# A change to a kernel

A Trainium2 kernel in raw Bass. Each change is traced through the code before it is run; then its result is given, and at the end why.

## The inputs

From the reference program:

~~~python
D_MODEL = 1024
BATCH = 1
SEQ = 512
DEPTH = 1
DEC_BATCH = 8
DEC_SEQ = 1
PAST_LEN = 4096
PAGE_SIZE = 128
CHUNK = 128
A_HEADS = 8
A_HEAD_DIM = D_MODEL // A_HEADS
A_WIDTH = A_HEADS * A_HEAD_DIM
B_HEAD_DIM = 64
B_HEADS = D_MODEL // B_HEAD_DIM
B_WIDTH = B_HEADS * B_HEAD_DIM
W_LORA = 64
A_LORA = 64
G_LORA = 128
SHIFT_WIDTH = 3 * B_WIDTH + W_LORA + A_LORA + G_LORA
OFF_U = 0
OFF_V = A_WIDTH
OFF_SHIFT = 2 * A_WIDTH
OFF_GATE_A = OFF_SHIFT + SHIFT_WIDTH
OFF_GATE_B = OFF_GATE_A + D_MODEL
IN_COLS = OFF_GATE_B + D_MODEL
N_GROUPS = 4
EXPERTS_PER_GROUP = 8
N_EXPERTS = N_GROUPS * EXPERTS_PER_GROUP
TOP_K = 2
D_EXPERT = 256
RMS_EPS = 1e-6
LN_EPS = 1e-5
GN_EPS = 64e-5
kernel_name = 'hybrid_sgu_rwkv7_hmoe_step'
~~~

The reference program's inputs, by name, type and shape:

~~~text
x_prompt: float32 [1, 512, 1024]
x_sample: float32 [8, 1, 1024]
state_wkv: float32 [1, 8, 16, 64, 64]
state_shift: float32 [1, 8, 3328]
norm_mix_w: float32 [1, 1024]
w_in: float32 [1, 1024, 7424]
sgu_ln_w: float32 [1, 8, 128]
sgu_ln_b: float32 [1, 8, 128]
sgu_w_s: float32 [1, 8, 128, 128]
sgu_b: float32 [1, 8, 128]
rwkv_mu: float32 [1, 3328]
w_lora_up: float32 [1, 64, 1024]
w_bias: float32 [1, 1024]
a_lora_up: float32 [1, 64, 1024]
a_bias: float32 [1, 1024]
g_lora_up: float32 [1, 128, 1024]
k_k: float32 [1, 1024]
k_a: float32 [1, 1024]
r_k: float32 [1, 16, 64]
lnx_w: float32 [1, 16, 64]
lnx_b: float32 [1, 16, 64]
proj_a: float32 [1, 1024, 1024]
proj_b: float32 [1, 1024, 1024]
w_out: float32 [1, 1024, 1024]
norm_ffn_w: float32 [1, 1024]
router_group: float32 [1, 1024, 4]
router_group_bias: float32 [1, 4]
router_expert: float32 [1, 1024, 32]
router_expert_bias: float32 [1, 32]
moe_w_gate: float32 [1, 32, 1024, 256]
moe_w_up: float32 [1, 32, 1024, 256]
moe_w_down: float32 [1, 32, 256, 1024]
norm_final_w: float32 [1024]
~~~

## The kernel

This version passes the check below. Parts that the changes do not touch are left out, as marked.

~~~python
import math
from contextlib import ExitStack
import concourse.bass as bass
from concourse import mybir
F32 = mybir.dt.float32
I32 = mybir.dt.int32
ALU = mybir.AluOpType
ACT = mybir.ActivationFunctionType
AX = mybir.AxisListType
P = 128
D = 1024
NK = D // P
# ... lines 13 to 15 left out
TH = T // 2
NT = TP // P
HD = 64
NP = D // P
CH = 64
NC = TP // CH
G = 2
GP = NP // G
LEVELS = (2, 4, 8, 16, 32)
# ... lines 25 to 31 left out
NG = 4
# ... lines 33 to 46 left out
    def __init__(self, eng, sem, base=0):
        self.eng, self.sem, self.n, self.base = eng, sem, 0, base
# ... lines 49 to 64 left out
        step.did(eng.scalar_tensor_tensor(out=t, in0=t, scalar=-0.5, in1=x, op0=ALU.mult, op1=ALU.mult))
        step.wait()
        step.did(eng.scalar_tensor_tensor(out=y, in0=t, scalar=1.5, in1=y, op0=ALU.add, op1=ALU.mult))
# ... lines 68 to 73 left out
    start, rows = VEC[name]
    return m.vecs[:, start:start + rows]
def open_phase(nc):
    ctx, sems = ExitStack(), []
    def sem(name):
        sems.append(nc.alloc_semaphore(name))
        return sems[-1]
    def close():
        nc.clear_and_free_semaphores(sems)
        nc.all_engine_barrier()
    ctx.callback(close)
    return ctx, (lambda n, s, d=F32: ctx.enter_context(nc.sbuf_tensor(n, s, d))), \
        (lambda n, s, d=F32: ctx.enter_context(nc.psum_tensor(n, s, d))), sem
def constants(eng, m, step, s_ident, wide):
    def select(view, op, base, pattern, cm, fill):
        step.wait()
        step.did(eng.affine_select(out=view, in_=view, compare_op=op, fill=fill, base=base,
                                   pattern=pattern, channel_multiplier=cm))
# ... lines 92 to 105 left out
        rows = m.causal[HD * half:HD * (half + 1), :]
# ... lines 107 to 117 left out
    for half in range(2):
        own = slice(HD * half, HD * (half + 1))
# ... lines 120 to 126 left out
    step.did(eng.scalar_tensor_tensor(out=out, in0=diff[:, :], scalar=mu, in1=cols[:, 1:T + 1],
                                      op0=ALU.mult, op1=ALU.add))
    step.wait()
def first_rows(eng, m, pair, own, sem):
    other = slice(HD, P) if own.start == 0 else slice(0, HD)
    which = own.start // HD
    first = m.cum[own, pair, 0:CH]
    then = m.cum[own, pair, 1:CH + 1]
    eng.tensor_tensor(m.bk[own, pair, own], m.br[own, pair, 0:CH], m.pi[own, pair, :], ALU.mult).then_inc(sem, 1)
# ... lines 136 to 141 stand in the diff
            last = eng.matmul(out[:, h, 0:TH], weights[:, k, :], xT[:, k, h * TH:(h + 1) * TH],
                              start=(k == 0), stop=(k == NK - 1))
    return last
def w_cols(w_in, at):
    return w_in[0, :, at].rearrange("(k p) c -> p k c", p=P)
def phase_inputs(nc, m, a):
    ctx, sb, ps, sem = open_phase(nc)
    with ctx:
# ... lines 150 to 165 left out
        rows = m.k_flat[:, 0:P]
        shift_rows = m.k_flat[0:SHIFT_ROWS, P:3 * P].rearrange("r (n c) -> r n c", n=2)
        wide = m.k_flat[:, 3 * P:(4 + len(LEVELS)) * P].rearrange("p (n c) -> p n c", c=P)
        lora_w = m.v_flat[:, 0:2 * NK * P].rearrange("p (n k c) -> p n k c", n=2, c=P)
        ws = m.v_flat[:, 2 * NK * P:(2 * NK + NP) * P].rearrange("p (h s) -> p h s", s=P)
# ... lines 171 to 179 stand in the diff
        (s_step, s_proj, s_cols, s_zw, s_za, s_tw, s_ta, s_ss, s_bo, s_ss_read, s_bo_read, s_kk, s_kk2,
         s_rkk, s_r_used, s_k_used, s_v_used, s_lw_used, s_rate_used, s_ln, s_rn) = \
            (sem("r_" + n) for n in names)
        used = [s_r_used, s_k_used, s_v_used]
        lo, hi = slice(0, HD), slice(HD, P)
        psx = [psp[0][:, 0], psp[0][:, 1], psp[1][:, 0], psp[1][:, 1]]
        psl = [psz, pss]
        psv, pst, psw, ps0 = pss[:, 0], pss[:, 1], psp[0], psz[:, 0, TH:TH + NP]
        s_x = [sem(f"t_x{j}") for j in range(NT + 1)]
        s_vec, s_sq, s_ms, s_rstd, s_scaled, s_xt, s_xe, s_zero, s_table, s_vt, s_ve, s_shift, s_ident, s_const = \
            (sem("t_" + n) for n in ("vec", "sq", "ms", "rstd", "scaled", "xt", "xe", "zero", "table", "vt", "ve", "shift",
                                     "ident", "const"))
        s_scaled_late = sem("t_scaled_late")
        s_pi, s_ex, s_norm_used, s_first = (sem("f_" + n) for n in ("pi", "ex", "norm_used", "first"))
        turn_order = (0, 1, NT, 2, 3)
        s_lora = sem("l_in")
        s_lora_w = [sem("l_w0"), sem("l_w1")]
        s_lp, s_le, s_lstep, s_xs, s_lt = (sem("l_" + n) for n in ("p", "e", "step", "xs", "t"))
        s_ws, s_wm, s_wt, s_we = (sem("w_" + n) for n in ("ws", "wm", "t", "e"))
        def load_vec(eng, name):
            start, n = VEC[name]
            eng.dma_start(rows[start:start + n, :], m.flat[name].rearrange("(r c) -> r c", c=P)).then_inc(s_vec, 16)
        block = ctx.enter_context(nc.Block())
        @block.gpsimd
        def _(eng):
# ... lines 205 to 211 left out
            for pair in range(NP):
                eng.wait_ge(s_ex, pair + 1)
                eng.wait_ge(s_norm_used, pair + 2)
                if pair < NP - 1:
                    first_rows(eng, m, pair, lo, s_first)
                first_rows(eng, m, pair, hi, s_first)
        @block.sync
        def _(eng):
# ... lines 220 to 224 left out
            for n in range(2):
                at = OFF_SHIFT + 3 * D + n * P
                eng.dma_start(lora_w[:, n], w_cols(a["w_in"], slice(at, at + P))).then_inc(s_lora_w[n], 16)
            eng.dma_start(ws[:, :, :], a["sgu_w_s"][0].rearrange("h t s -> t h s")).then_inc(s_ws, 16)
            def load(slot, pair):
                for j in range(3):
                    eng.dma_start(w[:, slot, j], w_cols(a["w_in"], bass.ds(pair * P + (OFF_SHIFT + j * D), P)))\
                       .then_inc(s_w[slot], 16)
                eng.dma_start(lw[0:HD, slot, :], a["w_lora_up"][0, :, bass.ds(pair * P, P)]).then_inc(s_w[slot], 16)
                eng.dma_start(lw[HD:P, slot, :], a["a_lora_up"][0, :, bass.ds(pair * P, P)]).then_inc(s_w[slot], 16)
# ... lines 235 to 241 left out
        def _(eng):
# ... lines 243 to 258 left out
            eng.transpose(psv[:, 0:NVEC], rows[0:NVEC, :], m.ident[0:NVEC, 0:NVEC]).then_inc(s_vt, 1)
# ... lines 260 to 284 left out
            for i in range(NP // 2):
                for h in range(2):
                    def proj(j):
                        n = 3 * h + j
                        eng.wait_ge(s_cols, i * 6 + (n + 1))
                        project(eng, psp[n % 2], w[:, h, j], m.xT).then_inc(s_proj, 1)
                    def low_rank():
                        eng.wait_ge(s_bo_read, i * 2 + h + 1)
                        eng.wait_ge(s_ss_read, i * 2 + h + 1)
                        eng.wait_ge(s_lora, 2)
                        for half in range(2):
                            at = slice(half * TH, (half + 1) * TH)
                            zw = eng.matmul(psz[:, half, 0:TH], lw[lo, h, :], m.lora_in[lo, at], start=True, stop=True)
                            za = eng.matmul(pss[:, half, 0:TH], lw[hi, h, :], m.lora_in[hi, at], start=True, stop=True)
                        zw.then_inc(s_zw, 1)
                        za.then_inc(s_za, 1)
                    def head_sums():
# ... lines 302 to 305 left out
                        for half in range(2):
                            at = slice(half * TH, (half + 1) * TH)
                            for own, other in ((lo, hi), (hi, lo)):
                                ss = eng.matmul(pss[own, half, 0:TH], m.ones[own, 0:HD], kk2[own, at], start=True, stop=True)
                                bo = eng.matmul(psz[own, half, 0:TH], m.ones[other, 0:HD], rkk[other, at], start=True, stop=True)
                        ss.then_inc(s_ss, 1)
                        bo.then_inc(s_bo, 1)
                    eng.wait_ge(s_w[h], i * 80 + 80)
                    proj(0)
                    low_rank()
# ... lines 316 to 321 stand in the diff
            eng.wait_ge(s_zero, 1)
            eng.activation(half[:, :], ms[:, :], ACT.Square).then_inc(s_table, 1)
            for name in VEC_NAMES[0:NVEC_ACT]:
                load_vec(eng, name)
            eng.dma_start(shift_rows[:, :, :], a["state_shift"][0].rearrange("t (c p) -> (t c) p", p=P)
# ... lines 327 to 336 left out
            for j in range(2, NT):
                eng.activation(x_tile[j], x_tile[j], ACT.Copy, scale=rstd[:, j:j + 1]).then_inc(s_scaled_late, 1)
            for n in range(2):
                eng.wait_ge(s_lp, n + 1)
                eng.activation(split(xcols[:, n, 1:T + 1]), halves(psl[n]), ACT.Copy).then_inc(s_le, 1)
                eng.wait_ge(s_xs, n + 1)
                if n == 0:
                    eng.activation(m.lora_in[0:HD, :], xs[0:HD, 0, :], ACT.Tanh).then_inc(s_lora, 1)
                    eng.activation(m.lora_in[HD:P, :], xs[HD:P, 0, :], ACT.Copy).then_inc(s_lora, 1)
                else:
                    eng.activation(m.gate_in[:, :], xs[:, 1, :], ACT.Tanh, scale=0.5).then_inc(s_lt, 1)
            with eng.Fori(0, NP // 2) as i:
                for h in range(2):
                    def copy_cols(j):
                        eng.wait_ge(s_proj, i * 6 + (3 * h + j + 1))
                        eng.wait_ge(used[j], i * 2 + h + 1)
                        eng.activation(split(cols[j][:, 1:T + 1]), halves(psp[(3 * h + j) % 2]), ACT.Copy).then_inc(s_cols, 1)
# ... lines 354 to 360 left out
                    half_tanh(ta, pss, s_za, s_rate_used, 1, s_ta)
                    copy_cols(1)
                    eng.wait_ge(s_kk, i * 2 + h + 1)
                    eng.wait_ge(s_norm_used, i * 2 + h + 1)
# ... lines 365 to 367 left out
                    eng.wait_ge(s_ss_read, i * 2 + h + 2)
# ... lines 369 to 371 left out
                    pair = bass.ds(i * 2 + h, 1)
                    eng.activation(m.pi[:, pair, :], m.cum[:, pair, 1:CH + 1], ACT.Exp, scale=-1.0).then_inc(s_pi, 1)
                    eng.wait_ge(s_pi, i * 2 + h + 1)
                    eng.activation(m.cum[:, pair, 0:CH + 1], m.cum[:, pair, 0:CH + 1], ACT.Exp).then_inc(s_ex, 1)
        @block.vector
        def _(eng):
            def root(first, last):
                at = slice(first, last)
                eng.wait_ge(s_sq, NT + 1 if first else last + 1)
                eng.tensor_scalar(ms[:, at], ms[:, at], 1.0 / D, RMS_EPS, ALU.mult, ALU.add).then_inc(s_ms, 1)
                eng.wait_ge(s_ms, 2 if first else 1)
                rsqrt(eng, Steps(eng, s_rstd, RSQRT_STEPS if first else 0), rstd[:, at], ms[:, at], half[:, at])
# ... lines 384 to 396 left out
            eng.tensor_copy(m.vecs[:, :], psv[:, 0:NVEC]).then_inc(s_ve, 1)
# ... lines 398 to 436 left out
            first = step.n
            for s in used + [s_lw_used, s_rate_used, s_ss_read, s_bo_read, s_norm_used]:
                eng.sem_inc(s, 1)
            with eng.Fori(0, NP // 2) as i:
                body = Steps(eng, s_step, i * RKV_STEPS + first)
                for h in range(2):
                    pair = i * 2 + h
                    def at(t):
                        return t[:, bass.ds(pair, 1), :].rearrange("p a t -> p (a t)")
                    def col(name, add=0):
                        return m.vecs[:, bass.ds(pair + (VEC[name][0] + add), 1)]
                    def shifted(j, out):
                        eng.wait_ge(s_cols, i * 6 + (3 * h + j + 3))
                        prev = m.shift_prev[:, bass.ds(pair + j * NP, 1), :].rearrange("p a t -> p (a t)")
                        shift_mix(eng, body, m, cols[j], out, out, col("rwkv_mu", j * NP), prev)
                        last = m.shift_last[:, :, bass.ds(pair + j * NP, 1)].rearrange("p t a -> p (t a)")
                        eng.tensor_copy(last, cols[j][:, TP:T + 1]).then_inc(used[j], 1)
                    shifted(0, at(m.r))
                    eng.wait_ge(s_tw, pair + 1)
# ... lines 456 to 458 left out
                    eng.tensor_scalar(m.lw_sample[:, bass.ds(pair, 1), :].rearrange("p a t -> p (a t)"), tw[:, TP:T],
# ... lines 460 to 463 left out
                    eng.wait_ge(s_ta, pair + 1)
                    body.did(eng.tensor_scalar(rate[:, :], ta[:, :], -1.0, m.half_bias[:, 2, bass.ds(pair, 1)], ALU.add, ALU.mult))
# ... lines 466 to 470 left out
                    for own, other in ((lo, hi), (hi, lo)):
                        last = eng.scalar_tensor_tensor(out=rkk[other, :], in0=at(m.r)[own], scalar=col("r_k")[own],
                                                        in1=at(m.k)[own], op0=ALU.mult, op1=ALU.mult)
                    last.then_inc(s_rkk, 1)
                    eng.wait_ge(s_kk, pair + 1)
                    eng.scalar_tensor_tensor(out=at(m.br), in0=ta[:, :], scalar=1.0, in1=at(m.kk), op0=ALU.add, op1=ALU.mult)\
                       .then_inc(s_rate_used, 1)
                    eng.wait_ge(s_ss, pair + 1)
                    eng.tensor_scalar(split(norm[:, :]), halves(pss), 1e-24, None, ALU.max).then_inc(s_ss_read, 1)
                    shifted(2, at(m.v))
                    eng.wait_ge(s_bo, pair + 1)
                    eng.tensor_tensor(split(at(m.bonus)), halves(psz), split(at(m.v)), ALU.mult).then_inc(s_bo_read, 1)
                    eng.wait_ge(s_rn, pair + 1)
                    body.did(eng.scalar_tensor_tensor(out=at(m.kk), in0=at(m.kk), scalar=-1.0, in1=norm[:, :],
                                                      op0=ALU.mult, op1=ALU.mult))
                    eng.wait_ge(s_rate_used, pair + 2)
                    eng.scalar_tensor_tensor(out=at(m.br), in0=at(m.br), scalar=0.5, in1=norm[:, :],
                                             op0=ALU.mult, op1=ALU.mult).then_inc(s_norm_used, 1)
                assert body.n == RKV_STEPS, body.n
            eng.wait_ge(s_ex, NP)
            eng.wait_ge(s_norm_used, NP + 1)
            first_rows(eng, m, NP - 1, lo, s_first)
def load_uv(eng, m, a, slot, h):
    for n, off in enumerate((OFF_V, 0)):
        eng.dma_start(m.w_uv[:, slot, n], w_cols(a["w_in"], slice(h * P + off, h * P + off + P))).then_inc(m.s_uv[slot], 16)
def phase_chunks(nc, m, a):
    ctx, sb, ps, sem = open_phase(nc)
    with ctx:
        pi, L, bk = m.pi, m.L, m.bk
        bkt = sb("ck_bkt", [P, NP, P])
        wv = sb("ck_wv", [P, NP, 2, HD])
# ... lines 502 to 504 left out
        Z = sb("ck_Z", [P, NP, CH])
        V = sb("ck_V", [P, NP, CH])
        rh = sb("ck_rh", [P, NP, HD])
        st = sb("ck_st", [P, NP, HD])
# ... lines 509 to 515 stand in the diff
        def pair_sems(name):
            return [sem(f"k_{name}{g}") for g in range(G)]
        s_eo, s_tb, s_zt, s_w, s_x, s_z, s_rhs, s_u, s_y, s_s = \
            (pair_sems(n) for n in ("eo", "tb", "zt", "w", "x", "z", "rhs", "u", "y", "s"))
        s_mb, s_lk, s_nb, s_bkt, s_v_e, s_x1, s_z1, s_w_e, s_x_e, s_z_e, s_rh_e, s_u_e, s_y_e, s_st, s_s0 = \
            (pair_sems(n) for n in ("mb", "lk", "nb", "bkt", "v_e", "x1", "z1", "w_e", "x_e", "z_e", "rh_e", "u_e",
                                    "y_e", "st", "s0"))
        NL = len(LEVELS)
        block = ctx.enter_context(nc.Block())
        def grp(g):
            return slice(g * GP, (g + 1) * GP)
        def b4(ap):
            return ap[:, 0:GP * P].rearrange("p (n c) -> p n c", c=P)
        def b64(ap, at=0):
            return ap[:, at:at + GP * HD].rearrange("p (n c) -> p n c", c=HD)
        lo, hi = slice(0, HD), slice(HD, P)
        def heads(g):
            for n in range(GP):
                for own, other in ((lo, hi), (hi, lo)):
                    yield n, g * GP + n, own, other
        def tokens(c):
            return slice(c * CH, (c + 1) * CH)
        def running(c, first, last):
            return m.cum[:, :, c * (CH + 1) + first:c * (CH + 1) + last]
        def a_rows(eng, c, rows, which):
            eng.tensor_tensor(L[rows, :, which, 0:CH], m.kk[rows, :, tokens(c)], running(c, 0, CH)[rows], ALU.mult)\
               .then_inc(s_ar, 1)
        def r_rows(eng, c, rows, which):
            eng.tensor_tensor(L[rows, :, which, CH:P], m.r[rows, :, tokens(c)], running(c, 1, CH + 1)[rows], ALU.mult)\
               .then_inc(s_ar, 1)
        def b_k_rows(eng, c, rows):
            at = tokens(c)
            others = hi if rows == lo else lo
            eng.tensor_tensor(bk[rows, :, rows], m.br[rows, :, at], pi[rows, :, :], ALU.mult).then_inc(s_bk, 1)
            eng.tensor_tensor(bk[rows, :, others], m.k[rows, :, at], pi[rows, :, :], ALU.mult).then_inc(s_bk, 1)
        @block.tensor
# ... lines 552 to 569 stand in the diff
                eng.wait_ge(s_mb[g], c + 1)
                for n, p, own, other in heads(g):
                    last = eng.matmul(b64(bank[g][0])[own, n, :], X[own, p, :], m.ident[own, own], start=True, stop=True)
                last.then_inc(s_zt[g], 1)
            def turn_bk_v(c, g):
                b = bank[g]
                if c:
                    eng.wait_ge(s_st[g], c)
                    eng.wait_ge(s_y_e[g], c)
                elif g == 1:
                    eng.wait_ge(s_sh_e, 1)
                    eng.wait_ge(s_sv_e, 1)
                for n in range(GP):
                    p = g * GP + n
                    eng.transpose(b4(b[2])[:, n, :], bk[:, p, :], m.ident[:, :])
                for n, p, own, other in heads(g):
                    last = eng.matmul(b64(b[3])[other, n, :], m.v[own, p, tokens(c)], m.ident[own, own], start=True, stop=True)
                last.then_inc(s_tb[g], 1)
            def level(c, lv):
                for g in range(G):
# ... lines 590 to 592 left out
                    else:
                        eng.wait_ge(s_z_e[g], c * (NL - 1) + lv)
                    for n, p, own, other in heads(g):
                        last = eng.matmul(b64(bank[g][1])[other if lv else own, n, :], nb[own, p, :], Z[own, p, :],
                                          start=True, stop=True)
                    last.then_inc(s_w[g], 1)
                for g in range(G):
                    if lv == 0:
                        eng.wait_ge(s_bkt[g], c + 1)
                        eng.wait_ge(s_v_e[g], c * 2 + 2)
                    else:
                        eng.wait_ge(s_x_e[g], c * NL + lv)
                    eng.wait_ge(s_w_e[g], c * NL + lv + 1)
                    for n, p, own, other in heads(g):
                        at = other if lv else own
                        if lv < NL - 1:
                            new_z = eng.matmul(b64(bank[g][2])[own, n, :], X[at, p, :], V[at, p, :], start=True, stop=True)
                        new_x = eng.matmul(b64(bank[g][3])[other, n, :], V[at, p, :], X[at, p, :], start=True, stop=True)
                    if lv < NL - 1:
                        new_z.then_inc(s_z[g], 1)
                    new_x.then_inc(s_x[g], 1)
            def old_state(c, g):
                b = bank[g]
                eng.wait_ge(s_s0[g], c * 2 + 2)
                for n in range(GP):
                    p = g * GP + n
                    eng.matmul(b64(b[0])[hi, n, :], L[:, p, 0, 0:CH], wv[:, p, 0, :], start=True, stop=True)
                    eng.matmul(b64(b[0])[lo, n, :], L[:, p, 1, 0:CH], wv[:, p, 1, :], start=True, stop=True)
                for n in range(GP):
                    p = g * GP + n
                    eng.matmul(b64(b[0], GP * HD)[lo, n, :], wv[:, p, 0, :], L[:, p, 0, CH:P], start=True, stop=True)
                    last = eng.matmul(b64(b[0], GP * HD)[hi, n, :], wv[:, p, 1, :], L[:, p, 1, CH:P], start=True, stop=True)
                last.then_inc(s_rhs[g], 1)
            def corrected(c, g):
                eng.wait_ge(s_rh_e[g], c * 2 + 2)
                eng.wait_ge(s_x_e[g], c * NL + NL)
                for n, p, own, other in heads(g):
                    last = eng.matmul(b64(bank[g][2])[own, n, :], X[other, p, :], rh[other, p, :], start=True, stop=True)
                last.then_inc(s_u[g], 1)
            def new_state(c, g):
                b = bank[g]
                eng.wait_ge(s_u_e[g], c * 2 + 2)
                for n in range(GP):
                    p = g * GP + n
                    eng.matmul(b64(b[2])[lo, n, :], bkt[:, p, 0:HD], wv[:, p, 0, :], start=True, stop=True)
                    last = eng.matmul(b64(b[2])[hi, n, :], bkt[:, p, HD:P], wv[:, p, 1, :], start=True, stop=True)
                last.then_inc(s_s[g], 1)
                mb = mbs[c % 2]
                for n in range(GP):
                    p = g * GP + n
# ... lines 643 to 654 stand in the diff
                    last = eng.matmul(bank[1][3][rows, n * HD:(n + 1) * HD],
# ... lines 656 to 668 stand in the diff
                for g in range(G):
                    old_state(c, g)
                for lv in range(2, NL):
                    level(c, lv)
                if c + 1 < NC:
                    scores(c + 1, 0)
                for g in range(G):
                    corrected(c, g)
                if c + 1 < NC:
                    scores(c + 1, 1)
                for g in range(G):
                    new_state(c, g)
            for g in range(G):
                eng.wait_ge(s_st[g], NC)
                for n in range(GP):
                    last = eng.transpose(b4(bank[g][2])[0:HD, n, :], st[:, g * GP + n, :], m.ident[:, :])
                last.then_inc(s_fin, 1)
            eng.wait_ge(m.s_uv[0], 32)
            project(eng, m.psv, m.w_uv[:, 0, 0], m.xT).then_inc(m.s_v0, 1)
        @block.scalar
        def _(eng):
            def exponentials(c):
                if c > 1:
                    eng.wait_ge(s_bk, c * 4 - 4)
                eng.activation(pi[:, :, :], running(c, 1, CH + 1), ACT.Exp, scale=-1.0).then_inc(s_pi, 1)
                eng.wait_ge(s_pi, c)
                eng.activation(running(c, 0, CH + 1), running(c, 0, CH + 1), ACT.Exp).then_inc(s_px, 1)
            eng.activation(V[:, 1, :].rearrange("p (b n) -> p b n", b=TS), m.lw_sample[:, :, :].rearrange("p n b -> p b n"),
                           ACT.Exp).then_inc(s_lw, 1)
            for n, t in ((0, m.r), (2, m.k), (3, m.v), (4, m.kk), (5, m.br)):
                eng.activation(V[:, n, :].rearrange("p (b n) -> p b n", b=TS), t[:, :, TP:T].rearrange("p n b -> p b n"),
                               ACT.Copy).then_inc(s_lw, 1)
# ... lines 701 to 706 stand in the diff
            def first_z(c):
# ... lines 708 to 732 stand in the diff
                            eng.wait_ge(s_z[g], c * (NL - 1) + lv + 1)
                            eng.activation(Z[:, grp(g), :], b64(bank[g][2]), ACT.Copy).then_inc(s_z_e[g], 1)
                    for g in range(G):
                        eng.wait_ge(s_x[g], c * NL + lv + 1)
                        eng.activation(X[:, grp(g), :], b64(bank[g][3]), ACT.Copy).then_inc(s_x_e[g], 1)
                    if lv == 0 and c + 1 < NC:
                        exponentials(c + 1)
                    if lv == 1:
                        for g in range(G):
                            eng.wait_ge(s_rhs[g], c + 1)
                            eng.activation(rh[:, grp(g), :], b64(bank[g][0]), ACT.Copy).then_inc(s_rh_e[g], 1)
                            eng.activation(m.r[:, grp(g), tokens(c)], b64(bank[g][0], GP * HD), ACT.Copy).then_inc(s_rh_e[g], 1)
                for g in range(G):
                    eng.wait_ge(s_u[g], c + 1)
                    eng.activation(wv[lo, grp(g), 0, :], b64(bank[g][2])[lo], ACT.Copy).then_inc(s_u_e[g], 1)
            for g in range(G):
                eng.wait_ge(s_fin, g + 1)
                eng.activation(sto[:, grp(g), :], b4(bank[g][2])[0:HD], ACT.Copy).then_inc(s_sto, 1)
# ... lines 751 to 763 stand in the diff
                eng.tensor_copy(wv[hi, grp(g), 1, :], b64(bank[g][2])[hi]).then_inc(s_u_e[g], 1)
            def new_state(c, g):
                eng.wait_ge(s_s[g], c + 1)
                if c:
                    eng.wait_ge(s_s0[g], c * 2 + 2)
                step.did(eng.tensor_tensor(st[:, grp(g), :], b64(bank[g][2]), st[:, grp(g), :], ALU.add))
                step.wait()
                eng.tensor_tensor(st[:, grp(g), :], st[:, grp(g), :],
                                  running(c, CH, CH + 1)[:, grp(g), :].to_broadcast([P, GP, HD]), ALU.mult).then_inc(s_st[g], 1)
                y = m.r[:, grp(g), tokens(c)]
                eng.wait_ge(s_y[g], c + 1)
                eng.wait_ge(s_rh_e[g], c * 2 + 2)
                eng.tensor_tensor(y, b64(bank[g][3]), y, ALU.add).then_inc(s_y_e[g], 1)
            for g in range(G):
                masked_n(0, g)
            for g in range(G):
                masked_k(0, g, hi, 0)
                masked_k(0, g, lo, 1)
            eng.wait_ge(s_zero, 2)
            for c in range(NC):
                eng.wait_ge(s_tb[0], c + 1)
                eng.tensor_copy(wv[hi, grp(0), 0, :], b64(bank[0][3])[hi]).then_inc(s_v_e[0], 1)
                eng.tensor_copy(wv[lo, grp(0), 1, :], b64(bank[0][3])[lo]).then_inc(s_v_e[0], 1)
                for lv in range(NL):
                    if lv == 0 and c == 0:
                        eng.wait_ge(s_sv, 1)
                    for g in range(G):
                        eng.wait_ge(s_w[g], c * NL + lv + 1)
                        eng.tensor_tensor(V[:, grp(g), :], b64(bank[g][1]),
                                          m.levels[:, lv + 1, :].unsqueeze(1).to_broadcast([P, GP, CH]), ALU.mult)\
                           .then_inc(s_w_e[g], 1)
                    if lv == 2 and c + 1 < NC:
# ... lines 796 to 798 left out
                        a_rows(eng, c + 1, lo, 0)
                    if lv == 3 and c + 1 < NC:
                        r_rows(eng, c + 1, lo, 0)
                if c + 1 < NC:
                    masked_n(c + 1, 0)
                    masked_k(c + 1, 0, hi, 0)
                for g in range(G):
                    corrected(c, g)
                if c + 1 < NC:
                    masked_k(c + 1, 0, lo, 1)
                    masked_n(c + 1, 1)
                for g in range(G):
                    new_state(c, g)
                if c + 1 < NC:
                    masked_k(c + 1, 1, hi, 0)
                    masked_k(c + 1, 1, lo, 1)
        @block.gpsimd
        def _(eng):
            def with_diagonal(c, g):
                eng.wait_ge(s_mb[g], c + 1)
                eng.tensor_tensor(nb[:, grp(g), :], mbs[c % 2][:, grp(g), 0:CH],
                                  m.ident2[:, :].unsqueeze(1).to_broadcast([P, GP, CH]), ALU.add).then_inc(s_nb[g], 1)
# ... lines 821 to 823 left out
                eng.tensor_tensor(X[:, grp(g), :], nb[:, grp(g), :],
                                  m.levels[:, 0, :].unsqueeze(1).to_broadcast([P, GP, CH]), ALU.mult).then_inc(s_x1[g], 1)
            eng.memset(st[:, :, :], 0.0).then_inc(s_zero, 1)
            eng.memset(wv[:, :, :, :], 0.0).then_inc(s_zero, 1)
            eng.wait_ge(s_zero, 2)
            for g in range(G):
                eng.sem_inc(s_s0[g], 2)
            for g in range(G):
                with_diagonal(0, g)
            for c in range(NC - 1):
                eng.wait_ge(s_pi, c + 1)
                eng.wait_ge(s_tb[0], c + 1)
                eng.wait_ge(s_tb[1], c + 1)
                for rows in (lo, hi):
# ... lines 838 to 841 left out
                a_rows(eng, c + 1, hi, 1)
                r_rows(eng, c + 1, hi, 1)
                for g in range(G):
                    with_diagonal(c + 1, g)
                eng.wait_ge(s_x1[1], c + 2)
                for g in range(G):
                    eng.wait_ge(s_st[g], c + 1)
                    eng.wait_ge(s_y[g], c + 1)
                    eng.tensor_copy(wv[hi, grp(g), 1, :], st[hi, grp(g), :]).then_inc(s_s0[g], 1)
        @block.sync
        def _(eng):
# ... lines 853 to 860 left out
            eng.wait_ge(s_sto, G)
# ... lines 862 to 864 left out
def phase_gating(nc, m, a):
    ctx, sb, ps, sem = open_phase(nc)
    with ctx:
# ... lines 868 to 882 left out
        psv = m.psv
        psu = ps("uv_psu", [P, 2, 512])
        pst = ps("uv_pst", [P, 512])
        psx = ps("uv_psx", [P, 512])
        psw = ps("uv_psw", [P, 512])
        pss = ps("uv_pss", [P, 512])
# ... lines 889 to 891 left out
        block = ctx.enter_context(nc.Block())
# ... lines 893 to 910 left out
        def _(eng):
            def v_columns(h):
                eng.wait_ge(m.s_uv[h % 2], (h // 2) * 32 + 32)
                eng.wait_ge(s_gv, h + 1)
                project(eng, psv, w[:, h % 2, 0], m.xT).then_inc(s_pv, 1)
# ... lines 916 to 924 left out
            def spatial(h):
                eng.wait_ge(s_vn, h + 1)
                eng.wait_ge(s_ya, h + 1)
                for c in range(NT):
                    eng.matmul(pss[:, c * P:(c + 1) * P], vn[:, c, :], m.wst[:, h, :], start=True, stop=True)
                eng.transpose(psw[:, 0:TS], vn[0:TS, NT, :], m.ident[0:TS, 0:TS]).then_inc(s_sp, 1)
            def first_gate(half):
                for k in range(NK):
                    last = eng.matmul(psv[:, half, 0:TH], m.w_merge[:, 0, 0, k, :], m.xT[:, k, half * TH:(half + 1) * TH],
# ... lines 934 to 948 left out
        def _(eng):
            eng.sem_inc(s_gv, 1)
            eng.sem_inc(s_gu, 1)
            def gelu_v(h):
# ... lines 953 to 956 left out
                eng.activation(split(gv[:, :]), halves(psv), ACT.Gelu_apprx_tanh).then_inc(s_gv, 1)
# ... lines 958 to 965 left out
        def _(eng):
# ... lines 967 to 971 left out
            with eng.Fori(0, NP // 2) as i:
                body = Steps(eng, s_step, i * GATING_STEPS)
                for x in range(2):
# ... lines 975 to 1010 left out
                    body.did(eng.tensor_tensor(gate[:, 0:TP].rearrange("p (c t) -> p c t", t=P),
                                               pss[:, :].rearrange("p (c t) -> p c t", t=P),
# ... lines 1013 to 1020 left out
def load_merge(eng, m, a, n):
    c = slice(n % NP * P, n % NP * P + P)
    gate, proj = (OFF_GA, "proj_a") if n < NP else (OFF_GB, "proj_b")
    eng.dma_start(m.w_merge[:, n % 4, 0], w_cols(a["w_in"], slice(gate + c.start, gate + c.stop))).then_inc(m.s_merge[n % 4], 16)
    eng.dma_start(m.w_merge[:, n % 4, 1], w_cols(a[proj], c)).then_inc(m.s_merge[n % 4], 16)
def phase_merge(nc, m, a):
    ctx, sb, ps, sem = open_phase(nc)
    with ctx:
# ... lines 1029 to 1043 left out
        psg = m.psv
        psp = ps("mg_psp", [P, 2, 512])
        psl = m.psA
        psn = [ps(f"mg_psn{n}", [P, 512]) for n in range(2)]
# ... lines 1048 to 1058 left out
        lo, hi = slice(0, HD), slice(HD, P)
        block = ctx.enter_context(nc.Block())
# ... lines 1061 to 1065 left out
        def _(eng):
            eng.dma_start(gl[:, :], a["g_lora_up"][0]).then_inc(s_gl, 16)
            eng.dma_start(m.gf[:, :], a["norm_ffn_w"].partition_broadcast(P).rearrange("p l d -> p (l d)")).then_inc(m.s_rt, 16)
            for name, cols in (("group", slice(0, NG)), ("expert", slice(NG, NG + NE))):
# ... lines 1070 to 1086 left out
        def _(eng):
# ... lines 1088 to 1093 left out
            for n in range(2 * NP):
# ... lines 1095 to 1106 left out
                if n == 5:
                    eng.wait_ge(s_ys, 1)
                    for rows in (lo, hi):
# ... lines 1110 to 1120 left out
                project(eng, psp, w[:, n % 4, 1], m.ya if n < NP else m.r).then_inc(s_pp, 1)
# ... lines 1122 to 1137 left out
        def _(eng):
            for n in range(2 * NP):
# ... lines 1140 to 1150 left out
                for p in pairs(n):
                    eng.wait_ge(s_l, p + 1)
                    eng.activation(split(og[:, p, :]), halves(psl), ACT.Copy).then_inc(s_og, 1)
# ... lines 1154 to 1169 left out
        def _(eng):
# ... lines 1171 to 1201 left out
            for n in range(2 * NP):
# ... lines 1203 to 1228 left out
                if n < NP:
                    eng.tensor_tensor(split(m.mg[:, n, :]), halves(psp), split(g[:, :]), ALU.mult).then_inc(s_mg, 1)
                else:
                    eng.tensor_tensor(split(t[:, :]), halves(psp), split(g[:, :]), ALU.mult).then_inc(s_mg, 1)
# ... lines 1233 to 1267 left out
def phase_tail(nc, m, a):
    ctx, sb, ps, sem = open_phase(nc)
    NTT = NT + 1
    NL = NG + NE
    with ctx:
# ... lines 1273 to 1283 left out
        logits = sb("ro_logits", [P, NTT, NL])
# ... lines 1285 to 1314 left out
        psB = m.psv
        psT = ps("tl_psT", [P, 2, 512])
        psC = ps("tl_psC", [P, 2, 512])
# ... lines 1318 to 1355 left out
        (s_w, s_o, s_os, s_lo, s_x2, s_sq, s_ms, s_xn, s_t1, s_t2, s_ts, s_te, s_te2, s_tes, s_r, s_lg, s_rts, s_zero,
         s_step) = (sem("o_" + n) for n in ("w", "o", "os", "lo", "x2", "sq", "ms", "xn", "t1", "t2", "ts", "te", "te2",
# ... lines 1358 to 1367 left out
        s_fx, s_diag, s_fp, s_fs, s_fsq, s_fo, s_out = \
            (sem("f_" + n) for n in ("x", "diag", "p", "s", "sq", "o", "out"))
# ... lines 1370 to 1374 left out
        halves_of = (slice(0, CAP), slice(CAP, P))
        final = (NT, 0, 1, 2, 3)
        code = ctx.enter_context(nc.Block())
# ... lines 1378 to 1439 left out
        def _(eng):
# ... lines 1441 to 1447 left out
            for t in (oh, rk, top, logits, member, pg):
                eng.memset(t[tuple([slice(None)] * len(t.shape))], 0.0).then_inc(s_io, 1)
# ... lines 1450 to 1491 left out
        def _(eng):
# ... lines 1493 to 1527 left out
            def scores(j):
                if j < NT:
                    eng.wait_ge(s_te, j + 1)
                    eng.wait_ge(s_te2, j + 1)
                else:
                    eng.wait_ge(s_tes, 1)
                for k in range(NK):
                    last = eng.matmul(psr[0:size[j], j * NL:(j + 1) * NL], xnT[:, j % 2, k, :] if j < NT else xnTs[:, k, :],
                                      m.rt[:, k, :], start=(k == 0), stop=(k == NK - 1))
                return last
# ... lines 1538 to 1565 left out
            scores(0)
            scores(NT).then_inc(s_r, 1)
# ... lines 1568 to 1571 left out
            scores(1)
# ... lines 1573 to 1576 left out
            scores(2).then_inc(s_r, 1)
# ... lines 1578 to 1588 left out
            scores(3).then_inc(s_r, 1)
# ... lines 1590 to 1689 left out
        def _(eng):
# ... lines 1691 to 1701 left out
            def evacuate(j, half, s_from, s_to):
# ... lines 1703 to 1705 left out
                eng.activation(xnT[:, j % 2, 4 * half:4 * half + 4, :], psT[:, half, :].rearrange("p (k t) -> p k t", t=P),
                               ACT.Copy).then_inc(s_to, 1)
# ... lines 1708 to 1730 left out
            def rows(at):
                eng.activation(xgT[:, at, 0:4, :], psT[:, 0, :].rearrange("p (k s) -> p k s", s=P), ACT.Copy).then_inc(s_xgT, 1)
            def silu(out, scale):
                eng.activation(sg[:, out, :], psg[out][:, 0:P], ACT.Silu, scale=scale).then_inc(s_sg, 1)
            def hidden(out):
                eng.activation(hT[:, out, :, :], psh[:, 0:P].rearrange("p (k s) -> p k s", s=CAP), ACT.Copy).then_inc(s_hte, 1)
# ... lines 1737 to 1777 left out
        def _(eng):
# ... lines 1779 to 1799 left out
            def stats(first, last):
                cols = slice(first, last)
# ... lines 1802 to 1809 left out
            def choose(group):
                first, count = at[group[0]], len(group)
                here = slice(first, first + count)
                lg = logits[:, here, :]
                for j in group:
                    n = size[j]
                    eng.scalar_tensor_tensor(out=logits[0:n, at[j], :], in0=psr[0:n, j * NL:(j + 1) * NL],
# ... lines 1817 to 1819 left out
                eng.wait_ge(s_lg, first + count)
                w32, b4, b32, most = trial[:, 0:count, :], q4[:, 0:count, :], marks[:, 0:count, :], mx[:, 0:count]
# ... lines 1822 to 1832 left out
                pick(lg[:, :, 0:NG], pg[:, here], pr[:, NE - NG:NE], b4, NG, b4, ALU.is_lt)
                by_group = lambda ap: ap.rearrange("p t (g e) -> p t g e", g=NG)
                for n in range(count):
                    step.did(eng.scalar_tensor_tensor(
                        out=w32[:, n, :].rearrange("p (g e) -> p g e", g=NG), in0=b4[:, n, :].unsqueeze(2).to_broadcast([P, NG, EG]),
                        scalar=-3e38, in1=lg[:, n, NG:NL].rearrange("p (g e) -> p g e", g=NG), op0=ALU.mult, op1=ALU.add))
# ... lines 1839 to 1846 left out
                for i in range(first, first + count):
                    step.did(eng.tensor_scalar(at_list[:, i, :, NE:2 * NE], oh[:, :, i, :], rstd[:, i:i + 1], None, ALU.mult))
            def place(first, last):
                count = last - first
                there = slice(first, last)
# ... lines 1852 to 1856 left out
                for i in range(first, last):
# ... lines 1858 to 1864 left out
            eng.tensor_tensor(m.rt[:, :, :], m.rt[:, :, :], vec(m, "norm_ffn_w").unsqueeze(2).to_broadcast([P, NK, NL]),
# ... lines 1866 to 2029 left out
            def root(first, last):
                cols = slice(first, last)
# ... lines 2032 to 2054 left out
def build(nc, a):
# ... lines 2056 to 2061 left out
    def scope(side="left"):
        ctx = ExitStack()
        return ctx, lambda name, shape, dt=F32: ctx.enter_context(nc.sbuf_tensor(name, shape, dt, side=side))
    whole, sb = scope()
    with whole:
# ... lines 2067 to 2072 stand in the diff
        m.s_low0 = whole.enter_context(nc.semaphore("s_low0"))
        m.s_wkv = whole.enter_context(nc.semaphore("s_wkv"))
        m.s_rt = whole.enter_context(nc.semaphore("s_rt"))
        m.s_w_out = whole.enter_context(nc.semaphore("s_w_out"))
        m.s_gate_up = [whole.enter_context(nc.semaphore(f"s_gate_up{x}")) for x in range(SLOTS)]
        m.s_down = [whole.enter_context(nc.semaphore(f"s_down{x}")) for x in range(SLOTS)]
# ... lines 2079 to 2089 left out
        with mixer:
# ... lines 2091 to 2103 left out
            with rwkv:
                m.k_flat, m.kk_flat, m.br_flat, m.v_flat = (sb(n + "_all", [P, NP * T]) for n in ("k", "kk", "br", "v"))
                m.k, m.kk, m.br, m.v = (t.rearrange("p (n t) -> p n t", t=T)
                                        for t in (m.k_flat, m.kk_flat, m.br_flat, m.v_flat))
                m.cum = spare.rearrange("p (n c) -> p n c", n=NP)
# ... lines 2109 to 2120 stand in the diff
            phase_gating(nc, m, a)
            early.close()
            merged, right = scope("right")
            m.mg_flat = right("mg", [P, NP * T])
            m.mg = m.mg_flat.rearrange("p (n t) -> p n t", t=T)
# ... lines 2126 to 2130 left out
            m.psA = across.enter_context(nc.psum_tensor("tl_psA", [P, 2, 512], F32))
            phase_merge(nc, m, a)
        late, sb = scope()
        with late:
# ... lines 2135 to 2139 left out
            merged.close()
            across.close()
# ... lines 2142 to 2155 left out
~~~

## The check

Each version is built for the chip and then run in the instruction-level simulator with its race detector on. The run must end, and the outputs must be finite and agree with the reference within bounds. A version can fail by a data race, a semaphore race, a deadlock, NaN or inf, wrong values, a read of memory that it has not written, or a refusal by the build. The simulator fills memory that was never written with NaN and refuses most reads of bytes that still belong to an earlier tile.

## Change 1, to the kernel above

~~~diff
--- before.py
+++ after.py
@@ -136,6 +136,14 @@
     eng.tensor_tensor(m.bk[own, pair, other], m.k[own, pair, 0:CH], m.pi[own, pair, :], ALU.mult).then_inc(sem, 1)
     eng.tensor_tensor(m.L[own, pair, which, 0:CH], m.kk[own, pair, 0:CH], first, ALU.mult).then_inc(sem, 1)
     eng.tensor_tensor(m.L[own, pair, which, CH:P], m.r[own, pair, 0:CH], then, ALU.mult).then_inc(sem, 1)
+def pair_scores(eng, m, banks, pair):
+    n, lo, hi = pair % GP, slice(0, HD), slice(HD, P)
+    one, other = (b[:, n * P:(n + 1) * P] for b in banks)
+    for rows, which in ((lo, 0), (hi, 1)):
+        eng.matmul(one[rows, :], m.bk[rows, pair, rows], m.L[rows, pair, which, :], start=True, stop=True)
+    for rows, others, which in ((lo, hi, 0), (hi, lo, 1)):
+        last = eng.matmul(other[others, :], m.bk[rows, pair, others], m.L[rows, pair, which, :], start=True, stop=True)
+    return last
 def project(eng, out, weights, xT):
     for h in range(2):
         for k in range(NK):
@@ -171,9 +179,9 @@
         xs = m.br_flat[:, 0:2 * T].rearrange("p (n t) -> p n t", n=2)
         xcols = m.br_flat[:, 2 * T:4 * T + 2].rearrange("p (n t) -> p n t", n=2)
         xdiff = m.br_flat[:, 4 * T + 2:5 * T + 2]
-        psp = [ps(f"rk_ps{n}", [P, 2, 512]) for n in range(2)]
+        psp = [m.psv, ps("rk_ps1", [P, 2, 512])]
         psz = ps("rk_psz", [P, 2, 512])
-        pss = ps("rk_pss", [P, 2, 512])
+        pss = m.ps1
         s_w = [sem("r_w0"), sem("r_w1")]
         names = ("step", "proj", "cols", "zw", "za", "tw", "ta", "ss", "bo", "ss_read", "bo_read",
                  "kk", "kk2", "rkk", "r_used", "k_used", "v_used", "lw_used", "rate_used", "ln", "rn")
@@ -316,6 +324,16 @@
                     proj(1)
                     proj(2)
                     head_sums()
+            eng.wait_ge(s_cols, 3 * NP + 1)
+            eng.wait_ge(s_first, 8 * GP + 4)
+            for pair in range(GP):
+                last = pair_scores(eng, m, (m.psv[:, 0], m.psv[:, 1]), pair)
+            last.then_inc(m.s_scored, 1)
+            eng.wait_ge(s_ss_read, NP + 1)
+            eng.wait_ge(s_first, 8 * (NP - 1) + 4)
+            for pair in range(GP, NP - 1):
+                last = pair_scores(eng, m, (m.ps1[:, 0], m.ps1[:, 1]), pair)
+            last.then_inc(m.s_scored, 1)
         @block.scalar
         def _(eng):
             eng.sem_inc(s_cols, 2)
@@ -509,7 +527,7 @@
         sh = m.lora_in[0:3 * NSH, 0:3 * P].rearrange("r (n c) -> r n c", n=3)
         sto = m.kk_flat[0:HD, 0:NP * P].rearrange("i (n c) -> i n c", c=P)
         bank = [[m.psv[:, 0], m.psv[:, 1], ps("ck_b02", [P, 512]), ps("ck_b03", [P, 512])],
-                [ps(f"ck_b1{n}", [P, 512]) for n in range(4)]]
+                [m.ps1[:, 0], m.ps1[:, 1], ps("ck_b12", [P, 512]), ps("ck_b13", [P, 512])]]
         s_step, s_zero, s_px, s_pi, s_ar, s_bk, s_fin, s_sto, s_out = \
             (sem("k_" + n) for n in ("step", "zero", "px", "pi", "ar", "bk", "fin", "sto", "out"))
         s_lw, s_sv, s_sh, s_sv_e, s_sh_e = (sem("k_" + n) for n in ("lw", "sv", "sh", "sv_e", "sh_e"))
@@ -552,18 +570,12 @@
         def _(eng):
             def scores(c, g):
                 b = bank[g]
-                if c:
-                    eng.wait_ge(s_ar, c * 4)
-                    eng.wait_ge(s_bk, c * 4)
-                    eng.wait_ge(s_rh_e[g], 2 * c)
-                    eng.wait_ge(s_w_e[g], c * NL)
-                for n in range(GP):
-                    p = g * GP + n
-                    for rows, which in ((lo, 0), (hi, 1)):
-                        eng.matmul(b4(b[0])[rows, n, :], bk[rows, p, rows], L[rows, p, which, :], start=True, stop=True)
-                    for rows, others, which in ((lo, hi, 0), (hi, lo, 1)):
-                        last = eng.matmul(b4(b[1])[others, n, :], bk[rows, p, others], L[rows, p, which, :],
-                                          start=True, stop=True)
+                eng.wait_ge(s_ar, c * 4)
+                eng.wait_ge(s_bk, c * 4)
+                eng.wait_ge(s_rh_e[g], 2 * c)
+                eng.wait_ge(s_w_e[g], c * NL)
+                for p in range(g * GP, (g + 1) * GP):
+                    last = pair_scores(eng, m, b[0:2], p)
                 last.then_inc(s_eo[g], 1)
             def turn_x(c, g):
                 eng.wait_ge(s_x1[g], c + 1)
@@ -643,12 +655,12 @@
                     eng.matmul(b64(b[3])[lo, n, :], wv[lo, p, 0, :], mb[lo, p, CH:P], start=True, stop=True)
                     last = eng.matmul(b64(b[3])[hi, n, :], wv[hi, p, 1, :], mb[hi, p, CH:P], start=True, stop=True)
                 last.then_inc(s_y[g], 1)
+            pair_scores(eng, m, bank[1][0:2], NP - 1).then_inc(s_eo[1], 1)
             for n in range(3):
                 last = eng.transpose(bank[1][2][0:3 * NSH, n * P:(n + 1) * P],
                                      m.shift_last[:, 3 * n:3 * n + 3, :].rearrange("p t c -> p (t c)"), m.ident[:, :])
             last.then_inc(s_sh, 1)
-            scores(0, 0)
-            scores(0, 1)
+            turn_bk_v(0, 0)
             eng.wait_ge(s_lw, 6)
             for n in range(6):
                 for rows in (lo, hi):
@@ -656,13 +668,10 @@
                                       V[rows, n, :], m.ident[rows, rows], start=True, stop=True)
             last.then_inc(s_sv, 1)
             for c in range(NC):
-                if c == 0:
-                    for g in range(G):
-                        turn_bk_v(c, g)
                 for g in range(G):
                     turn_x(c, g)
-                if c:
-                    for g in range(G):
+                for g in range(G):
+                    if c or g:
                         turn_bk_v(c, g)
                 level(c, 0)
                 level(c, 1)
@@ -701,6 +710,8 @@
             eng.wait_ge(s_sh, 1)
             eng.activation(sh[:, :, :], bank[1][2][0:3 * NSH, 0:3 * P].rearrange("r (n c) -> r n c", n=3), ACT.Copy)\
                .then_inc(s_sh_e, 1)
+            eng.wait_ge(s_tb[0], 1)
+            eng.activation(bkt[:, grp(0), :], b4(bank[0][2]), ACT.Copy).then_inc(s_bkt[0], 1)
             eng.wait_ge(s_sv, 1)
             eng.activation(m.sv[:, :, :], bank[1][3][:, 0:6 * HD].rearrange("p (n j) -> p n j", n=6), ACT.Copy)\
                .then_inc(s_sv_e, 1)
@@ -708,25 +719,24 @@
                 for g in range(G):
                     eng.wait_ge(s_zt[g], c + 1)
                     eng.activation(Z[:, grp(g), :], b64(bank[g][0]), ACT.Copy).then_inc(s_z1[g], 1)
-            def turned(c):
-                for g in range(G):
-                    b = bank[g]
-                    eng.wait_ge(s_tb[g], c + 1)
-                    eng.activation(bkt[:, grp(g), :], b4(b[2]), ACT.Copy).then_inc(s_bkt[g], 1)
-                    if g == 1:
-                        eng.activation(wv[hi, grp(g), 0, :], b64(b[3])[hi], ACT.Copy).then_inc(s_v_e[g], 1)
-                        eng.activation(wv[lo, grp(g), 1, :], b64(b[3])[lo], ACT.Copy).then_inc(s_v_e[g], 1)
+            def turned(c, g):
+                b = bank[g]
+                eng.wait_ge(s_tb[g], c + 1)
+                eng.activation(bkt[:, grp(g), :], b4(b[2]), ACT.Copy).then_inc(s_bkt[g], 1)
+                if g == 1:
+                    eng.activation(wv[hi, grp(g), 0, :], b64(b[3])[hi], ACT.Copy).then_inc(s_v_e[g], 1)
+                    eng.activation(wv[lo, grp(g), 1, :], b64(b[3])[lo], ACT.Copy).then_inc(s_v_e[g], 1)
             eng.wait_ge(s_zero, 2)
             for c in range(NC):
-                if c == 0:
-                    turned(c)
                 first_z(c)
                 if c:
                     for g in range(G):
                         eng.wait_ge(s_st[g], c)
                         eng.wait_ge(s_y[g], c)
                         eng.activation(wv[lo, grp(g), 0, :], st[lo, grp(g), :], ACT.Copy).then_inc(s_s0[g], 1)
-                    turned(c)
+                for g in range(G):
+                    if c or g:
+                        turned(c, g)
                 for lv in range(NL):
                     if lv < NL - 1:
                         for g in range(G):
@@ -751,13 +761,18 @@
         @block.vector
         def _(eng):
             step = Steps(eng, s_step)
+            def scored(c, g):
+                if c == 0:
+                    eng.wait_ge(m.s_scored, g + 1)
+                if c or g:
+                    eng.wait_ge(s_eo[g], c + g)
             def masked_n(c, g):
-                eng.wait_ge(s_eo[g], c + 1)
+                scored(c, g)
                 eng.tensor_tensor(mbs[c % 2][:, grp(g), :], b4(bank[g][0]),
                                   m.causal[:, :].unsqueeze(1).to_broadcast([P, GP, P]), ALU.mult).then_inc(s_mb[g], 1)
             def masked_k(c, g, rows, which):
                 mask = m.causal[:, :].unsqueeze(1).to_broadcast([P, GP, P])
-                eng.wait_ge(s_eo[g], c + 1)
+                scored(c, g)
                 eng.tensor_tensor(L[rows, grp(g), which, :], b4(bank[g][1])[rows], mask[rows], ALU.mult).then_inc(s_lk[g], 1)
             def corrected(c, g):
                 eng.wait_ge(s_u[g], c + 1)
@@ -2067,6 +2082,7 @@
         m.s_merge = [whole.enter_context(nc.semaphore(f"s_merge{x}")) for x in range(4)]
         m.s_uv = [whole.enter_context(nc.semaphore(f"s_uv{x}")) for x in range(2)]
         m.s_S = whole.enter_context(nc.semaphore("s_S"))
+        m.s_scored = whole.enter_context(nc.semaphore("s_scored"))
         m.s_v0 = whole.enter_context(nc.semaphore("s_v0"))
         m.s_gate0 = whole.enter_context(nc.semaphore("s_gate0"))
         m.s_w_hi = whole.enter_context(nc.semaphore("s_w_hi"))
@@ -2109,12 +2125,14 @@
                 m.pi = sb("ck_pi", [P, NP, CH])
                 m.L = sb("ck_L", [P, NP, 2, P])
                 m.bk = sb("ck_bk", [P, NP, P])
+                across, banks = ExitStack(), ExitStack()
+                m.psv = across.enter_context(nc.psum_tensor("psv", [P, 2, 512], F32))
+                m.ps1 = banks.enter_context(nc.psum_tensor("ps1", [P, 2, 512], F32))
                 phase_inputs(nc, m, a)
                 early, right = scope("right")
                 m.w_uv = right("w_uv", [P, 2, 2, NK, P])
-                across = ExitStack()
-                m.psv = across.enter_context(nc.psum_tensor("psv", [P, 2, 512], F32))
                 phase_chunks(nc, m, a)
+                banks.close()
             m.ya = mixer.enter_context(nc.sbuf_tensor("ya", [P, NP, T], F32))
             m.S = spare[:, 0:HD * HD].rearrange("p (i j) -> p i j", j=HD)
             m.w_merge = mixer.enter_context(nc.sbuf_tensor("w_merge", [P, 4, 2, NK, P], F32))
~~~

### Trace

1. Hunks in order.
- `pair_scores` is new: per pair, four matmuls from `m.bk` and `m.L` into columns `n*P:(n+1)*P` of two banks, n = pair % GP.
- Inputs phase: `psp[0]` becomes `m.psv` and `pss` becomes `m.ps1`.
- Tail of the inputs PE program: waits on `s_cols`, `s_first` and `s_ss_read`, scores for pairs 0..6, and two increments of `m.s_scored`.
- Chunks phase: `bank[1][0:2]` becomes `m.ps1`.
- `scores` loses its c == 0 case. The PE start now scores pair 7 and calls `turn_bk_v(0, 0)` early; `turn_bk_v(0, 1)` moves after `turn_x`.
- ACT: the `bkt` group 0 copy moves early, and `turned(c, g)` is split.
- DVE: `scored(c, g)` waits on `m.s_scored` and `s_eo`.
- Build: `m.s_scored` is new; `m.psv` and `m.ps1` are allocated before the inputs phase, with `banks.close()` after chunks.

2. PSUM space. The printed inputs tensors are psv 2 banks, ps1 2, rk_ps1 2 and rk_psz 2, which is 8. Chunks has psv 2, ps1 2, b02, b03, b12 and b13, again 8. Gating has psv 2, psu 2 and four singles, which is 8, and ps1 has been released before it. PSUM has 8 banks of 2 KiB per partition, so all three fit.

3. Shapes in `pair_scores`. `m.psv[:, 0]` is [128, 512]; pair 3 gives columns 384:512 and pair 4 gives 0:128. The first loop writes rows lo with `m.bk[lo, pair, lo]` (K = 64, M = 64, N = 128), and the second writes the other half. These equal the removed `b4(b[0])[rows, n, :]` forms. Each matmul has start and stop set and nothing accumulates, so clearing bits over a bank quadrant loses no sum.

4. Is `m.psv` free at the first scoring? `s_cols` starts at 2 and gets 24 copies, ending at 26. Projections use `psp[(3h+j) % 2]`; over all pairs the last on `psp[0]` is number 22, counted from 0. Its copy is the 23rd and brings `s_cols` to 25 = 3*8+1. ACT may still be reading projection 23, which sits in rk_ps1, another bank. `eng.wait_ge(s_cols, 3 * NP + 1)` closes this.

5. Is `m.ps1` free? The last reader is DVE's `tensor_scalar(split(norm...), halves(pss)...)`, which increments `s_ss_read`. One `sem_inc` plus 8 pairs gives 9 = NP+1, the awaited value. The ACT read of `pss` by `half_tanh` precedes the last head sums. Clean.

6. Who increments `s_first`? `first_rows` has four `.then_inc(sem, 1)`. GpSimd does lo and hi for pairs 0..6 (56) and hi for pair 7 (4), 60 in all. DVE does `first_rows(eng, m, NP - 1, lo, s_first)`, 4 more. The total is 64.

7. The first wait is `8 * GP + 4` = 36. Data for pairs 0..3 needs 32 GpSimd increments. DVE contributes at most 4, so 36 implies at least 32 from GpSimd, and the rows have been written. The second wait is 60, which implies at least 56 from GpSimd, so pairs 0..6 have been written. As a matter of data the slack of 4 is enough.

8. Is each wait met by one fixed set of increments? DVE's four follow `wait_ge(s_ex, NP)` and `wait_ge(s_norm_used, NP + 1)`. Neither depends on PE passing its `s_first` wait, nor on GpSimd having reached pair 4. So 36 can be 36 from GpSimd, or 32 plus DVE's 4. At 60 the mixture is an ordinary case: after 56, GpSimd's pair 7 hi rows and DVE's pair 7 lo rows run side by side, and 60 may be 60+0, 58+2 or 56+4. Both waits lie below the total of 64 and two unordered engines supply the remainder. Different increments can therefore meet either wait.

9. Do other shared semaphores do this? `s_ar` gets two DVE and two GpSimd increments per chunk and is awaited at `c * 4`. `s_u_e[g]` gets one each from ACT and DVE and is awaited at `c*2+2`. Those waits take a complete round, and the next round is held back by them. No printed wait before this change was partial on `s_first`. No line closes step 8 as a question of semaphore order.

10. Crossing the phase. The last scoring matmuls increment `m.s_scored` to 1 and then 2. It lives in `whole`, so the phase clear does not touch it. DVE waits g+1. `s_eo[0]` reaches c after `scores(c, 0)`; `s_eo[1]` is 1 after pair 7 and c+1 after `scores(c, 1)`, so `wait_ge(s_eo[g], c + g)` is right for c = 0, 1 and 7. `masked_k(0, ...)` overwrites `L` only after the scores that read it.

11. Chunk start order. PE does pair 7, the shift transposes, `turn_bk_v(0, 0)` without a wait into b02 and b03, the six transposes after `s_lw` 6, then `turn_x` for both groups, `turn_bk_v(0, 1)` after `s_sh_e` and `s_sv_e`, and then `level`. ACT supplies `s_lw`, the sh copy, bkt group 0 after `s_tb[0]` 1, the sv copy, `first_z(0)` and `turned(0, 1)`. Every wait on either side has its producer earlier on the other, so no cycle appears. `wv` is written by ACT only after `s_zero` 2.

12. Later chunks. For c > 0 PE still does both `turn_x` and then both `turn_bk_v`, and ACT keeps first_z, states, turned. `scores(c, g)` keeps its four waits, and c is at least 1 at every remaining call. Level 0 still waits for `s_bkt` and `s_v_e` before writing banks 2 and 3. Lines 590 to 592 are not printed, but the change does not touch them.

13. Weighing. Banks, counts, values and liveness trace clean. The one open fault is the pair of PE waits on `s_first` at 36 and 60, which mixed GpSimd and DVE increments can meet. The data they guard is in place either way, so a check concerned only with data would let this through. A detector that wants each wait tied to a definite set of increments should report it at the end of the inputs phase. The forecast is a semaphore race, with a substantial chance that the slack is accepted.

Verdict before the run: it fails with a semaphore race (chance of passing: 44 in 100).

### Result

The version failed with a semaphore race.

~~~text
SemaphoreRace: DVE (I-1697) increments semaphore 175:f_first from 56 to 57 and is not ordered after PE (I-988)'s wait for it >= 36, which can be met by Pool (I-150) (incremented it to 1), Pool (I-151) (incremented it to 2), Pool (I-152) (incremented it to 3), Pool (I-153) (incremented it to 4), Pool (I-154) (incremented it to 5), Pool (I-155) (incremented it to 6), Pool (I-156) (incremented it to 7), Pool (I-157) (incremented it to 8), Pool (I-160) (incremented it to 9), Pool (I-161) (incremented it to 10), Pool (I-162) (incremented it to 11), Pool (I-163) (incremented it to 12), Pool (I-164) (incremented it to 13), Pool (I-165) (incremented it to 14), Pool (I-166) (incremented it to 15), Pool (I-167) (incremented it to 16), Pool (I-170) (incremented it to 17), Pool (I-171) (incremented it to 18), Pool (I-172) (incremented it to 19), Pool (I-173) (incremented it to 20), Pool (I-174) (inc
~~~

## Trying a fix

Step 8 found this fault. The message's DVE increment of `f_first` from 56 to 57 belongs to pair 7's lo rows, and PE's wait for 36 is the first of the two. A repair must leave `s_first` to GpSimd alone, with waits at 32 and 56.

~~~diff
--- before.py
+++ after.py
@@ -199,5 +199,6 @@
                                      "ident", "const"))
         s_scaled_late = sem("t_scaled_late")
-        s_pi, s_ex, s_norm_used, s_first = (sem("f_" + n) for n in ("pi", "ex", "norm_used", "first"))
+        s_pi, s_ex, s_norm_used, s_first, s_first_lo = \
+            (sem("f_" + n) for n in ("pi", "ex", "norm_used", "first", "first_lo"))
         turn_order = (0, 1, NT, 2, 3)
         s_lora = sem("l_in")
@@ -326,10 +327,10 @@
                     head_sums()
             eng.wait_ge(s_cols, 3 * NP + 1)
-            eng.wait_ge(s_first, 8 * GP + 4)
+            eng.wait_ge(s_first, 8 * GP)
             for pair in range(GP):
                 last = pair_scores(eng, m, (m.psv[:, 0], m.psv[:, 1]), pair)
             last.then_inc(m.s_scored, 1)
             eng.wait_ge(s_ss_read, NP + 1)
-            eng.wait_ge(s_first, 8 * (NP - 1) + 4)
+            eng.wait_ge(s_first, 8 * (NP - 1))
             for pair in range(GP, NP - 1):
                 last = pair_scores(eng, m, (m.ps1[:, 0], m.ps1[:, 1]), pair)
@@ -508,5 +509,5 @@
             eng.wait_ge(s_ex, NP)
             eng.wait_ge(s_norm_used, NP + 1)
-            first_rows(eng, m, NP - 1, lo, s_first)
+            first_rows(eng, m, NP - 1, lo, s_first_lo)
 def load_uv(eng, m, a, slot, h):
     for n, off in enumerate((OFF_V, 0)):
~~~

GpSimd makes all 60 increments of `s_first` in order, so 32 covers exactly pairs 0 to 3 and 56 pairs 0 to 6; every later increment follows the counted ones. DVE's rows of pair 7 are read only in the next phase. The new risks are one more semaphore, a left-out wait on `s_first`, and a fault in the moved chunk start that the early stop hid. The traced counts make these unlikely. Chance of passing: 84 in 100.

The patched version passed the check.

The pass confirms that one engine's increments on `s_first` with waits at 32 and 56 satisfy the check; the patched version was not run on a chip. The patch removes the reported race and adds no order: DVE counts on its own semaphore, and both early scoring blocks stay. It costs one more semaphore. It mends no read of unwritten rows, because by step 7 the old waits already covered the data.

The sentence "A repair must leave `s_first` to GpSimd alone, with waits at 32 and 56" is too strict. By the rule below, ordering DVE's increments after the waits, or after the increments that the waits counted, would also do. With GpSimd alone on `s_first`, waits at 36 and 60 would also be met by one engine's increments in order. No such version was run. No run tested the wait at 56 alone, and the printed lines show no other place to mend.

## Why change 1 failed

For a wait for at least a count, an increment that it did not count is safe when ordered after the wait, or after the increments that the wait counted. This is settled from the tools' source. DVE's four were ordered after neither; Pool's later ones follow the counted ones. Before the change no printed line waited on `s_first`, so the two engines' mixed increments met no wait there. The data was safe by the arithmetic of step 7; no chip run is shown.

The trace in hindsight. The forecast was right. Step 8 decided it, and the counts in steps 4 to 6 hold.

Step 3 misplaces the writes in `pair_scores`: its first loop writes both row halves of bank `one`, and its second loop writes both row halves of bank `other`, not "the other half". That does not touch the finding.

Step 11 has two slips. "the six transposes after `s_lw` 6" are 12 matmuls, six values of n times two row halves. "Every wait on either side has its producer earlier on the other" is too wide: `turn_x` waits for `s_x1`, which Pool increments, and `s_mb`, which DVE increments. Neither touches the finding.

The result settles the doubt in step 13: slack of 4 that keeps the data safe does not satisfy the checker. The pass of the patched version supports the bank and chunk-start checks in the simulator only.

To carry over. When a change adds a wait at an intermediate value of a semaphore, list every engine that increments it. If an increment that the wait need not count can stand in for one that it counted, and is ordered neither after the wait nor after the increments that it counted, the checker reports a race, even where the threshold's slack covers the data.
